# A change to a kernel

A Trainium2 kernel in raw Bass. Each change is traced through the code before it is run; then its result is given, and at the end why.

## The inputs

From the reference program:

~~~python
D_MODEL = 1024
BATCH = 1
SEQ = 256
DEPTH = 2
CTX_LEN = 256
GRID_W = 64
N_EVEN = (DEPTH + 1) // 2
N_ODD = DEPTH // 2
A_GROUPS = 4
A_GROUP_DIM = 128
A_WIDTH = A_GROUPS * A_GROUP_DIM
A_CHUNK = 128
B_HEADS = 4
B_HEAD_DIM = 128
B_WIDTH = B_HEADS * B_HEAD_DIM
B_CONV = 3
GDN_CHUNK = 64
AB_SPLITS = (A_WIDTH, 2 * A_WIDTH, 2 * A_WIDTH + 3 * B_WIDTH, 2 * A_WIDTH + 4 * B_WIDTH,
             2 * A_WIDTH + 4 * B_WIDTH + 2 * B_HEADS)
AB_IN = 2 * A_WIDTH + 4 * B_WIDTH + 4 * B_HEADS
AB_MIX = A_WIDTH + B_WIDTH
C_HEADS = 8
C_NOPE = 128
C_ROPE = 64
C_VDIM = 128
C_Q_LORA = 384
C_KV_LORA = 256
C_IN = C_Q_LORA + C_KV_LORA + C_ROPE
Q_BLOCK = 128
ROPE_THETA = 10000.0
D_FF = 2816
FFN_CONV = 3
EPS = 1e-6
DEPTH_2 = 1
HEAD_DIM = 64
MIX_WIDTH = D_MODEL
N_HEADS_A = (MIX_WIDTH // 2) // HEAD_DIM
N_HEADS_B = (MIX_WIDTH // 2) // HEAD_DIM
D_NOPE = HEAD_DIM
D_ROPE = HEAD_DIM // 2
KV_RANK = 2 * HEAD_DIM
V_DIM = HEAD_DIM
IDX_HEADS = 8
IDX_DIM = HEAD_DIM
TOPK_MAX = 256
def setup_inputs(seed=0):
    out = dict(first_inputs(seed))
    for name, value in second_inputs(seed + 1).items():
        if name != "x":
            out[name + "_2"] = value
    return out
def setup_inputs(seed=0):
    import zlib
    import numpy as np
    out = dict(_drawn_inputs(seed))
    spreads = {}
    factors = {'a_ln_g': 5.429,
     'a_ln_b': 7.828,
     'b_norm_g': 3.759,
     'mla_q_norm_g': 8.0,
     'mla_kv_norm_g': 4.925,
     'kv_norm_g_2': 8.0,
     'norm_cross_g_2': 8.0,
     'norm_mem_g_2': 8.0,
     'norm_mlp_g_2': 9.67,
     'norm_final_g_2': 7.434}
    for name, (base, spread) in spreads.items():
        noise = np.random.default_rng([zlib.crc32(name.encode()), seed]).standard_normal(out[name].shape)
        drawn = base * np.exp(spread * noise) if base else spread * noise
        out[name] = __import__('jax').numpy.asarray(drawn.astype(out[name].dtype))
    for name, factor in factors.items():
        out[name] = (out[name] * factor).astype(out[name].dtype)
    return out
~~~

## The kernel

This version passes the check below. Parts that the changes do not touch are left out, as marked.

~~~python
# ... lines 1 to 3 stand in the diff
P = 128
D = 1024
KC = D // P
SEQ = 256
T2 = 2 * SEQ
D_FF = 2816
FC = D_FF // P
D_FF_2 = 4096
HEADS = 4
EPS = 1e-6
NEG = -1e30
# ... lines 15 to 20 left out
COL_AT = {}
_n = 0
for _name, _w in COLS:
    COL_AT[_name] = _n
# ... lines 25 to 31 left out
for _name, _w in GDN_TABLES:
# ... lines 33 to 36 left out
for _name, _w in LATE_TABLES:
# ... lines 38 to 43 left out
B0, T0 = {}, {}
_b = _t = 0
for _name, _nb, _nt in STAGES:
    B0[_name], T0[_name] = _b, _t
# ... lines 48 to 50 left out
NORMS = [("n1_0", 8, T2), ("n2_0", 8, T2), ("n1_1", 8, T2), ("cq", 3, SEQ), ("ckv", 2, T2), ("mem", 8, SEQ), ("n2_1", 8, SEQ), ("mix", 8, SEQ),
         ("final1", 8, SEQ), ("kv2", 1, SEQ), ("cross", 8, SEQ), ("mlp", 8, SEQ), ("final2", 8, SEQ)]
NORM_I = {n: i for i, (n, _, _) in enumerate(NORMS)}
SPLIT = {"n1_0", "n2_0", "n1_1", "cq", "ckv", "n2_1", "mix", "cross", "mem", "mlp"}
# ... lines 55 to 64 stand in the diff
A_ALL = 96
# ... lines 66 to 71 left out
    cum = [j <= i, j >= i]
# ... lines 73 to 118 left out
        m, _, k, _ = b.shape
# ... lines 120 to 184 left out
DONE_BLOCK, DONE_TILE = {}, {}
# ... lines 186 to 214 left out
def two_blocks_kernel(nc, x_in, mem_in, a_head, a_stream, cond_rows, w_stream, cols, gdn_tables, late_tables, ident, ws_t, bs_row, ln_rows, w_uk, w_uv, out):
    F32, F32R = mybir.dt.float32, mybir.dt.float32r
    ALU, ACT, AXES = mybir.AluOpType, mybir.ActivationFunctionType, mybir.AxisListType
    ds = bass.ds
    ctx = ExitStack()
    with ctx:
# ... lines 221 to 223 left out
        def place(name, shape, dt=F32):
            size = 4
            for s in shape[1:]:
                size *= s
            size = -(-size // 32) * 32
            t = nc.alloc_sbuf_tensor_at(name, shape, dt, offset=cursor[0])
            cursor[0] += size
            assert cursor[0] <= end, (name, cursor[0] - end)
            return t
# ... lines 233 to 237 left out
        X = place("x", [P, KC, T2])
        C = place("cols_sb", [P, NCOLS])
        MOD = place("mod", [P, 2, 6, KC, 2])
        GM = place("gains", [P, 2, 2, KC, 2])
        ID = place("ident_sb", [P, P])
        ONES = place("ones", [P, P])
        STD = place("std", [P, T2])
        SM = place("small", [P, 72])
        XP = place("conv_in", [P, 2, 2, SEQ + 2])
        tmp_at = cursor[0]
        TMP = place("tmp", [P, KC, T2])
# ... lines 249 to 256 left out
        C1 = place("conv_mid", [P, 2, T2])
        SG = place("silu_g", [P, T2])
        A32 = place("act", [P, T2])
# ... lines 260 to 264 left out
        GA = place("gate_a", [40, T2])
# ... lines 266 to 272 stand in the diff
        WS = place("ws_sb", [P, 4, P])
        BS = place("bs_sb", [1, 512])
        decay_at = cursor[0]
        DT = place("decay", [P, 2, HEADS, P])
        ER = place("exp_cum", [P, 2, HEADS, P])
        cursor[0] = decay_at
        VN = place("v_new", [P, 2, HEADS, P])
        SD = place("state_decayed", [P, 2, HEADS, P])
# ... lines 281 to 285 left out
        QKV = place("qkv", [P, 12, T2])
        UV = place("uv", [P, 8, T2])
        GATE = place("gate", [P, 4, T2])
# ... lines 289 to 298 stand in the diff
        CB0 = place("cond_rows0", [P, 2, D])
# ... lines 300 to 307 left out
        S = place("state", [P, 2, HEADS, P])
# ... lines 309 to 314 left out
        KBG = place("k_beta_g", [P, 4, HEADS, P])
        KD = place("k_decay", [P, 4, HEADS, P])
# ... lines 317 to 343 left out
        IX = place("index", [P, 2, SEQ])
        RL = place("relu", [P, 2, SEQ])
        AM = place("top_mask", [P, 2, SEQ])
        WE = place("w_eff", [P, 2, 8])
# ... lines 348 to 355 left out
        QC = place("cross_q", [P, 8, SEQ])
# ... lines 357 to 365 left out
        PB = place("probs", [P, 3, T2])
# ... lines 367 to 375 left out
        def lead(name):
            return 2 if B0[name] < B0["in1"] else 3
# ... lines 378 to 381 left out
        PL = [ctx.enter_context(nc.psum_tensor(f"proj{i}", [P, 512], F32)) for i in range(2)]
        BK = [ctx.enter_context(nc.psum_tensor(f"bank{i}", [P, 512], F32)) for i in range(6)]
# ... lines 384 to 389 left out
        def col(name, j=0):
            return C[:, COL_AT[name] + j:COL_AT[name] + j + 1]
        def gtab(name, j=0, w=P):
            return GTAB[:, GDN_AT[name] + j * w:GDN_AT[name] + (j + 1) * w]
        def ltab(name, j=0, w=SEQ):
            return LTAB[:, LATE_AT[name] + j * w:LATE_AT[name] + (j + 1) * w]
        def sem(name):
# ... lines 397 to 402 stand in the diff
        w_high, w_low, pe_done, tile_out, a_used = map(sem, ("w_high_ready", "w_low_ready", "pe_done", "tile_out", "a_used"))
        cond_ready, mod_ready, init, m_sum, m_rows, m_acc = map(
            sem, ("cond_ready", "mod_ready", "init", "m_sum", "m_rows", "m_acc"))
        rows_in = [sem(f"rows_in{i}") for i in range(2)]
# ... lines 407 to 413 stand in the diff
        sc_w, sc_v, sc_s, sc_state, sc_o, sc_out, sc_sd = ([sem(f"{n}{d}") for d in range(2)] for n in (
# ... lines 415 to 417 left out
        A = {n: sem(n) for n in names}
# ... lines 419 to 434 left out
        CRS = Layer("cross", 4, 2, 2, 32, 12, 256 ** -0.5)
        LAT = slice(SEQ, T2)
        CTX = slice(0, SEQ)
# ... lines 438 to 453 left out
        def chunk_tile(k, d):
            return k if d == 0 else 1 - k
# ... lines 456 to 463 left out
        GATES, UV_AT, GATE_AT = 12, 13, 21
        ROWS_AT = {17: 0, 19: 1, 21: 2, 23: 3}
        def rows_banks(st, q):
            return ROWS[0] if st == 0 else ROWS[q % 2]
        def squared(j):
            return (SQQ if j < 4 else SQK)[:, j % 4, :]
# ... lines 470 to 491 left out
        def _(pe):
# ... lines 493 to 501 left out
            def tile(n, t, x, width, off=0):
                weights(n, off)
                free_bank(t, off)
                for k in range(KC):
                    w = slice(k * P, (k + 1) * P)
                    last = mm3(PL[t % 2][:, 0:width], wh(n)[:, w], wl(n)[:, w], HH[:, k, x], HL[:, k, x], k == 0, k == KC - 1)
                last.then_inc(pe_done, 1)
# ... lines 509 to 522 left out
            def h_ready(name):
                return lambda k: (n_lo, NORM_S0[name] + k + 1)
# ... lines 525 to 536 left out
            def norm_spread(name):
                pe.wait_ge(n_std, NORM_I[name] + 1)
                for t in range(NORMS[NORM_I[name]][2] // P):
                    last = mm(BK[0][:, t * P:(t + 1) * P], STD[:, 8 + t:9 + t].to_broadcast([P, P]), ID[:], start=True, stop=True)
                last.then_inc(n_bc, 1)
            def norm(name):
                norm_sum(name)
                norm_spread(name)
# ... lines 545 to 555 left out
            for m in range(A_FIRST):
                pe.wait_ge(m_rows, m // 4 + 1)
                nc.tensor.transpose(BK[1][:, 2 * m:2 * m + 2], MR[0:2, m // 4, m % 4 * P:(m % 4 + 1) * P], ID[0:2, 0:2]).then_inc(a_used, 1)
            norm_spread("n1_0")
# ... lines 560 to 592 stand in the diff
                for h in range(HEADS):
                    mm(bank(2 + 2 * tl, 4, P)[:, h, :], QKV[:, 4 + h, tok], QKV[:, 4 + h, tok], start=True, stop=True)
                    last = mm(bank(3 + 2 * tl, 4, P)[:, h, :], QKV[:, 4 + h, tok], QKV[:, h, tok], start=True, stop=True)
# ... lines 596 to 612 stand in the diff
                        o = BK[5][:, 0:64].rearrange("p (t d r) -> p t d r", t=4, d=2)[:, :, d, :]
                        g = GTOK[:, :, 4 * d:4 * d + 4]
                        mm(o[:, :, 0:4], gtab("cum", d), g, start=True, stop=True)
# ... lines 616 to 629 stand in the diff
            def values_keys(st, k):
                if k in TURNS[st]:
                    tl = TURNS[st].index(k)
                    tok = slice(st * SEQ + tl * P, st * SEQ + (tl + 1) * P)
                    if tl:
                        pe.wait_ge(G["gv_vb"], 2 * (2 * st + tl))
                        pe.wait_ge(G["gv_k"], 2 * (2 * st + tl))
# ... lines 637 to 654 left out
            def spatial_products(k):
                if 4 <= k < 8:
                    t = k - 4
                    pe.wait_ge(ws_in, 48)
                    pe.wait_ge(G["ln_v"], t + 1)
                    if t >= 2:
                        pe.wait_ge(G["sp_y"], t - 1)
                    mm(PL[t % 2][:], ONES[0:1, :], BS[:], start=True, stop=False)
# ... lines 663 to 684 left out
            for st in range(2):
                if st:
# ... lines 687 to 689 left out
                    for q in range(4):
                        rows(1, q)
                        if q < 2:
                            key_products(1, q)
                pe.wait_ge(G["gb_at"], 4 * st + 3)
                def first_product(k):
                    lev, q = LEVELS[k]
                    b, at = k % 2, NSTEP * st
# ... lines 698 to 810 left out
            def down(layer, ah, al, width):
# ... lines 812 to 831 left out
                else:
# ... lines 833 to 841 stand in the diff
                    for s in range(4):
                        tile(B0[name] + s, T0[name] + s, x, width, 4 * i)
# ... lines 844 to 1002 left out
            for b in range(4):
                moving("in2_v", HH, HL, SEQ, (b,), 2, 4)
# ... lines 1005 to 1011 stand in the diff
# ... lines 1012 to 1036 left out
            pe.wait_ge(tile_out, T0["out2"] + 2)
# ... lines 1038 to 1053 left out
            for a in range(DSA.n + 3):
                pair_step(DSA, a, dsa_scores, dsa_values)
                if a >= 6 and a % 2 == 0:
# ... lines 1057 to 1064 stand in the diff
                mm(o[:, 0:SEQ], QC[:, 2 * h, q], KCR[:, 2 * h, :], start=True, stop=False)
                return mm(o[:, 0:SEQ], QC[:, 2 * h + 1, q], KCR[:, 2 * h + 1, :], start=False, stop=True)
            def cross_values(h, qt, pt):
# ... lines 1068 to 1070 left out
                        last = mm(o[:, c, qt * P:(qt + 1) * P], VC[:, k, h * 256 + c * P:h * 256 + (c + 1) * P], pt[:, k, :], start=(k == 0), stop=(k == 1))
# ... lines 1072 to 1079 stand in the diff
# ... lines 1080 to 1093 left out
        def _(sp):
# ... lines 1095 to 1143 left out
                    next_w(B0["in1"] + s, 4 * i)
# ... lines 1145 to 1151 stand in the diff
        def _(pool):
# ... lines 1153 to 1168 left out
            pool.wait_ge(gdn_in, 16)
# ... lines 1170 to 1176 stand in the diff
                nc.gpsimd.tensor_tensor(q_decayed(st, q), QKV[:, 0:HEADS, tok], ER[:, z % 2, :, :], ALU.mult).then_inc(G["gb_q"], 1)
# ... lines 1178 to 1194 left out
                        nc.gpsimd.tensor_tensor(CT[:, b, :, :], AT[:, q, :, :], mask, ALU.mult).then_inc(G["lv_ct"], 1)
# ... lines 1196 to 1211 left out
            pool.wait_ge(n_lo, NORM_S0["n2_0"] + KC)
            pool.dma_start(CB1[:], cond_rows).then_inc(rows_in[1], 16)
# ... lines 1214 to 1220 stand in the diff
            pool.wait_ge(tile_out, T0["dn1"] + KC + 2)
# ... lines 1222 to 1233 left out
        QCF = QC[:].rearrange("p a b -> p (a b)")
        QKVF = QKV[:].rearrange("p a b -> p (a b)")
        XF = X[:].rearrange("p a b -> p (a b)")
        MODF = MOD[:].rearrange("p a b c d -> p (a b c d)")
        NORM_OUT = {"cq": (CQH, CQL), "ckv": (CKH, CKL)}
        def norm_src(name, k):
# ... lines 1240 to 1247 left out
            return X[:, k, :] if NORMS[NORM_I[name]][2] == T2 else X[:, k, LAT]
# ... lines 1249 to 1255 stand in the diff
        @block.scalar
        def _(act):
            f = nc.scalar.activation
            steps = [0]
            def link(ins):
                steps[0] += 1
                ins.then_inc(act_step, 1)
                act.wait_ge(act_step, steps[0])
            def split(n, off=0):
                if n >= NBLK:
                    return
                act.wait_ge(w_landed[n % 4], 16 * (n // 4 + 1) + 4 * off)
                if n >= 2:
                    act.wait_ge(pe_done, DONE_BLOCK[slot_before(n)] + off)
                f(wh(n), RAW[:, n % 4, :], ACT.Copy).then_inc(w_high, 1)
            def done(t, off=0):
                act.wait_ge(pe_done, DONE_TILE[t] + off)
            def norm_start(name):
                i = NORM_I[name]
                f(SM[:, 32 + i:33 + i], col("one"), ACT.Sqrt)
# ... lines 1276 to 1282 stand in the diff
            def norm_root(name):
                i = NORM_I[name]
                width = NORMS[i][2]
                features = {"cq": 384, "ckv": 256, "kv2": 128}.get(name, D)
                act.wait_ge(n_ss, i + 1)
                for t in range(width // P):
                    last = f(STD[:, t:t + 1], SUMS[t][:, 0:1], ACT.Sqrt, scale=1.0 / features, bias=col("eps"))
                last.then_inc(n_root, 1)
            def norm_high(name, some=None):
                _, nch, width = NORMS[NORM_I[name]]
# ... lines 1293 to 1299 stand in the diff
                        for x, s in streams(name):
# ... lines 1301 to 1307 left out
            def norm(name, ready):
                norm_start(name)
                for k in range(NORMS[NORM_I[name]][1]):
                    square(name, k, ready(k))
                norm_end(name)
            def chunk_squares(name, k, ready):
                if name == "final1":
                    act.wait_ge(*ready)
                    f(squares("mix", k), norm_src("mix", k), ACT.Square, scale=col("final1", k)).then_inc(n_sq, 1)
# ... lines 1317 to 1329 stand in the diff
                act.wait_ge(conv_done, cv + k + 1 + per * it)
                n = width // SEQ
                f(XP[:, k % 2, 0:n, 1:SEQ + 1], PL[t % 2][:, 0:width].rearrange("p (s t) -> p s t", s=n), ACT.Copy)
                f(C1[:, k % 2, 0:width], PL[t % 2][:, 0:width], ACT.Identity, scale=C[:, ds(taps + 3 * k + 1 + 3 * per * it, 1)]).then_inc(tile_out, 1)
# ... lines 1334 to 1349 left out
            f(CB0[:], CB0[:], ACT.Silu).then_inc(cond_ready, 1)
# ... lines 1351 to 1362 stand in the diff
                act.wait_ge(G["g_rows"], 1)
# ... lines 1364 to 1368 left out
                f(SM[0:8, 4:5], C[0:8, COL_AT["a_log"]:COL_AT["a_log"] + 1], ACT.Exp)
# ... lines 1370 to 1406 stand in the diff
# ... lines 1407 to 1438 left out
            for st in range(2):
# ... lines 1440 to 1453 left out
                act.wait_ge(G["gb_q"], 4 * st + 4)
# ... lines 1455 to 1461 stand in the diff
            act.wait_ge(G["on_y"], 1)
            f(HH[:, 4:8, CTX], QKV[:, 8:12, CTX], ACT.Copy).then_inc(G["on_hi"], 1)
# ... lines 1464 to 1508 left out
            def project(name, evac, loops=2):
                with act.Fori(0, loops) as i:
                    for s in range(4):
                        split(B0[name] + s + lead(name), 4 * i)
                        evac(s, i)
            def copy_to(name, flat, width):
                def evac(s, i):
                    done(T0[name] + s, 4 * i)
                    f(flat[:, ds(s * width + 4 * width * i, width)], PL[(T0[name] + s) % 2][:, 0:width], ACT.Copy).then_inc(tile_out, 1)
                return evac
# ... lines 1519 to 1560 left out
            def attend(ly, out_bank, out_chunks):
                for a in range(ly.steps):
                    w = ly.kt * P
                    if a < ly.n:
                        r = a % 3
# ... lines 1566 to 1572 stand in the diff
# ... lines 1573 to 1629 left out
            square("kv2", 0, (tile_out, T0["in2"] + LAT_KV + 3))
# ... lines 1631 to 1642 left out
            for j in range(SIDE):
# ... lines 1644 to 1659 left out
                if j >= DIL_AT:
                    pair_step(DIL, j - DIL_AT, lambda e: BK[4 + e][:].rearrange("p (c q) -> p c q", c=2), lambda h, e: h[:, 4 + 2 * e:6 + 2 * e, LAT])
# ... lines 1662 to 1680 stand in the diff
            v = nc.vector
            steps = [0]
            def link(ins):
                steps[0] += 1
                ins.then_inc(dve_step, 1)
                dve.wait_ge(dve_step, steps[0])
            def low(n, off=0):
                if n >= NBLK:
                    return
                dve.wait_ge(w_high, n + 1 + off)
                v.tensor_tensor(wl(n), RAW[:, n % 4, :], wh(n), ALU.subtract).then_inc(w_low, 1)
# ... lines 1692 to 1705 left out
            def norm(name):
                i = NORM_I[name]
# ... lines 1708 to 1714 stand in the diff
# ... lines 1715 to 1738 left out
                v.tensor_tensor(gain, C[:, COL_AT["final1"]:COL_AT["final1"] + KC], C[:, COL_AT["mix"]:COL_AT["mix"] + KC], ALU.mult)
# ... lines 1740 to 1792 left out
            with dve.Fori(0, 3) as i:
                for s in range(4):
# ... lines 1795 to 1824 stand in the diff
                    last = v.tensor_tensor(AT[x, q, :, :], keys_[x, :, x], dt[x, :, x], ALU.mult)
                last.then_inc(G["gb_at"], 1)
                x, y = first_half(q), last_half(q)
                v.tensor_tensor(AX[x, tl, :, :], keys_[x, :, y], dt[x, :, y], ALU.mult).then_inc(G["gb_ax"], 1)
            v.memset(GT[:], 0.0).then_inc(G["g_rows"], 1)
            for t in range(GATES, 24):
# ... lines 1831 to 1834 left out
                    v.tensor_scalar(GT[0:8, :], GA[0:8, :], SM[0:8, 4:5], -1.0, ALU.mult, ALU.mult).then_inc(G["g_soft"], 1)
                if t == 14:
# ... lines 1837 to 1854 stand in the diff
# ... lines 1855 to 1992 left out
            def project(name, width=None, gate=None, loops=2):
                with dve.Fori(0, loops) as i:
                    for s in range(4):
                        if width:
                            add(name, s, gate, width, i, 4)
                        low(B0[name] + s + lead(name), 4 * i)
# ... lines 1999 to 2096 left out
            def attend(ly, out_bank, out_chunks):
                for a in range(ly.steps):
                    w = ly.kt * P
                    if a < ly.n:
# ... lines 2101 to 2107 stand in the diff
                        dve.wait_ge(A["at_p"], ly.a0 + p + 1)
# ... lines 2109 to 2121 left out
                    v.tensor_scalar(SA[:, 1, r, :], SA[:, 0, r, :], -1.0, None, ALU.mult).then_inc(A["at_m"], 1)
# ... lines 2123 to 2148 left out
                    v.scalar_tensor_tensor(x, x, col("final1", k), BK[0][:, LAT], ALU.mult, ALU.mult).then_inc(n_xn, 1)
# ... lines 2150 to 2169 left out
            for j in range(SIDE):
# ... lines 2171 to 2189 left out
                if j >= DIL_AT:
                    pair_step(DIL, j - DIL_AT, lambda e: BK[4 + e][:].rearrange("p (c q) -> p c q", c=2), lambda h, e: h[:, 4 + 2 * e:6 + 2 * e, LAT],
# ... lines 2192 to 2223 stand in the diff
    import concourse.bacc as bacc
# ... lines 2225 to 2233 left out
~~~

## The check

Each version is built for the chip and then run in the instruction-level simulator with its race detector on. The run must end, and the outputs must be finite and agree with the reference within bounds. A version can fail by a data race, a semaphore race, a deadlock, NaN or inf, wrong values, a read of memory that it has not written, or a refusal by the build. The simulator fills memory that was never written with NaN and refuses most reads of bytes that still belong to an earlier tile.

## Change 1, to the kernel above

~~~diff
--- before.py
+++ after.py
@@ -1,3 +1,4 @@
+import math
 from contextlib import ExitStack
 import concourse.bass as bass
 from concourse import mybir
@@ -55,10 +56,13 @@
 MODULATED = {"n1_0": (0, 0), "n2_0": (0, 3), "n1_1": (1, 0), "n2_1": (1, 3)}
 SUMMED = ("n1_0", "n2_0", "n1_1", "n2_1", "mix", "final1", "cross", "mlp", "final2")
 EARLY = KC - 2
+UNSCALED = ("cross", "mlp")
+NORM_X0 = {}
 NORM_C0, NORM_S0 = {}, {}
 _c = _s = 0
 for _name, _nc, _ in NORMS:
     NORM_C0[_name], NORM_S0[_name] = _c, _s
+    NORM_X0[_name] = _c - sum(n for m, n, _ in NORMS[:NORM_I[_name]] if m in UNSCALED)
     _c += _nc
     _s += _nc if _name in SPLIT else 0
 A_FIRST = 16
@@ -266,7 +270,6 @@
         GB = place("gate_b", [40, T2])
         GT = place("gate_t", [40, T2])
         SQQ = place("q_squares", [P, 4, T2])
-        L2 = place("qk_lengths", [P, 2, 32])
         cursor[0] = tmp_at
         CT = place("lev_ct", [P, 2, HEADS, 64])
         M1 = place("lev_m1", [P, 2, HEADS, 64])
@@ -289,10 +292,12 @@
         GTAB = place("gdn_tab", [P, NGDN])
         GTOK = place("g_tok", [P, 4, 40])
         GC = place("g_cum", [P, 4, 2, 8])
-        EG = place("e_cum", [P, 4, 2, HEADS])
-        EK = place("e_rest", [P, 4, 2, HEADS])
-        BE = place("beta_e", [P, 4, 2, HEADS])
-        GEND = place("g_end", [P, 2, 2, HEADS])
+        L2 = place("qk_lengths", [P, 4, 8])
+        LR = place("qk_log_factors", [P, 4, 8])
+        RP = place("log_rows", [P, 4, 2, HEADS])
+        CP = place("log_cols", [P, 4, 2, HEADS])
+        EX = place("factors", [P, 4, 4, 2, HEADS])
+        BE, EK, BR, GE = (EX[:, i, :, :, :] for i in range(4))
         inverse_at = cursor[0]
         WT = place("w_t", [P, 4, HEADS, P])
         cursor[0] = inverse_at
@@ -397,6 +402,7 @@
             return ctx.enter_context(nc.semaphore(name))
         cols_in, x_ready, gdn_in, ws_in, late_in, uk_in, mem_ready, out_done = map(
             sem, ("cols_in", "x_ready", "gdn_in", "ws_in", "late_in", "uk_in", "mem_ready", "out_done"))
+        dn_scaled = sem("dn_scaled")
         a_first = [sem(f"a_first{i}") for i in range(4)]
         w_landed = [sem(f"w_landed{i}") for i in range(4)]
         a_landed = [sem(f"a_landed{i}") for i in range(2)]
@@ -407,7 +413,7 @@
         n_sq, n_early, n_ss, n_root, n_std, n_bc, n_xn, n_hi, n_lo = map(sem, ("n_sq", "n_early", "n_ss", "n_root", "n_std", "n_bc", "n_xn", "n_hi", "n_lo"))
         conv_mid, conv_done, silu_done, act_done, act_hi, act_lo = map(sem, ("conv_mid", "conv_done", "silu_done", "act_done", "act_hi", "act_lo"))
         dve_step, act_step = sem("dve_step"), sem("act_step")
-        names = ("l2_sq l2_ss l2_root l2_std l2_bc l2_done g_rows g_in g_soft g_tr g_tok g_cs g_cum g_exp gb_r gb_d gb_e gb_at gb_ax gb_q gb_k "
+        names = ("l2_sq l2_ss l2_log g_fac g_rows g_in g_soft g_tr g_tok g_cs g_cum g_exp gb_r gb_d gb_e gb_at gb_ax gb_q gb_k "
                  "gv_t gv_vb gv_k u_zero lv_ct lv_m lv_m1 lv_x lv_u lv_tu uw_ready u_out w_out on_sq on_ss on_root on_std on_bc on_n on_y on_hi y_b "
                  "vt_t vt_out ln_mean ln_sq ln_std ln_r ln_n ln_g ln_v sp_s sp_y sp_hi y_a").split()
         G = {n: sem(n) for n in names}
@@ -560,33 +566,27 @@
             first_tiles("in0", slice(0, T2), T2, h_ready("n1_0"))
             for s in (2, 3):
                 tile(s, s, slice(0, T2), T2)
-            with pe.Fori(1, 3) as i:
-                for s in range(4):
-                    tile(s, s, slice(0, T2), T2, 4 * i)
             def lengths(j):
                 pe.wait_ge(G["l2_sq"], j + 1)
                 for t in range(4):
                     last = mm(BK[4][:, 8 * t + j:8 * t + j + 1], squared(j)[:, t * P:(t + 1) * P], ONES[:, 0:1], start=True, stop=True)
                 last.then_inc(G["l2_ss"], 1)
-            def inverse_lengths(some):
-                pe.wait_ge(G["l2_std"], 1)
-                for j in some:
-                    if j >= 4:
-                        pe.wait_ge(G["l2_done"], j - 3)
-                    for t in range(4):
-                        last = mm(BK[1 + j % 4][:, t * P:(t + 1) * P], L2[:, 1, 8 * t + j:8 * t + j + 1].to_broadcast([P, P]), ID[:], start=True, stop=True)
-                    last.then_inc(G["l2_bc"], 1)
+            for t in range(4, GATES):
+                tile(t, t, slice(0, T2), T2)
+                lengths(t - 4)
             def rows(st, q):
                 tl, d, z = q // 2, q % 2, 4 * st + q
                 tt = 2 * st + tl
                 if st == 0 and q:
                     pe.wait_ge(G["gb_at"], z)
+                    pe.wait_ge(G["gb_e"], 2 * z)
                 elif q >= 2:
                     pe.wait_ge(G["gb_at"], z - 1)
+                    pe.wait_ge(G["gb_e"], 2 * z - 2)
                 sums, betas = rows_banks(st, q)
                 for h in range(HEADS):
-                    mm(sums[:, h * P:(h + 1) * P], GTOK[:, tt, 4 * d + h:4 * d + h + 1].to_broadcast([P, P]), gtab("cum", d), start=True, stop=True)
-                    last = mm(betas[:, h * P:(h + 1) * P], GTOK[:, tt, 32 + 4 * d + h:33 + 4 * d + h].to_broadcast([P, P]), ID[:], start=True, stop=True)
+                    mm(sums[:, h * P:(h + 1) * P], RP[:, tt, d, h:h + 1].to_broadcast([P, P]), ID[:], start=True, stop=True)
+                    last = mm(betas[:, h * P:(h + 1) * P], BR[:, tt, d, h:h + 1].to_broadcast([P, P]), ID[:], start=True, stop=True)
                 last.then_inc(G["gb_r"], 1)
             def key_products(st, tl):
                 tok = slice(st * SEQ + tl * P, st * SEQ + (tl + 1) * P)
@@ -596,17 +596,12 @@
                 last.then_inc(G["gb_k"], 1)
             for t in range(GATES, 25):
                 tile(t, t, slice(0, T2), T2)
-                if t == 12:
-                    for j in range(4):
-                        lengths(j)
                 if t == 13:
                     pe.wait_ge(G["g_soft"], 1)
                     for x in range(4):
                         last = nc.tensor.transpose(BK[0][:, 40 * x:40 * x + 40], GT[0:40, x * P:(x + 1) * P], ID[0:40, 0:40])
                     last.then_inc(G["g_tr"], 1)
                 if t == 14:
-                    for j in range(4, 8):
-                        lengths(j)
                     pe.wait_ge(G["g_tok"], 1)
                     pe.wait_ge(gdn_in, 16)
                     for d in range(2):
@@ -616,14 +611,12 @@
                         last = mm(o[:, :, 4:8], ONES[:], g, start=True, stop=True)
                     last.then_inc(G["g_cs"], 1)
                 if t == 15:
-                    inverse_lengths(range(4))
+                    pe.wait_ge(silu_done, 8)
+                    key_products(0, 0)
                 if t == 16:
-                    inverse_lengths(range(4, 8))
-                if t == 17:
-                    pe.wait_ge(G["l2_done"], 8)
                     pe.wait_ge(G["g_cum"], 1)
-                    for tl in range(2):
-                        key_products(0, tl)
+                    key_products(0, 1)
+                    pe.wait_ge(G["g_fac"], 1)
                 if t in ROWS_AT:
                     rows(0, ROWS_AT[t])
             pe.wait_ge(tile_out, 27)
@@ -833,9 +826,11 @@
                     with pe.Fori(0, 2) as i:
                         for m in range(4):
                             one(m, i, 4, m == 0)
-            def project(name, x, width, ready=None, loops=2):
+            def project(name, x, width, ready=None, loops=2, beside=None):
                 if ready:
                     first_tiles(name, x, width, ready)
+                    if beside:
+                        norm_sum(beside)
                     for s in (2, 3):
                         tile(B0[name] + s, T0[name] + s, x, width)
                 with pe.Fori(1 if ready else 0, loops) as i:
@@ -1005,7 +1000,7 @@
                 if b == 0:
                     norm_spread("kv2")
                 if b == 2:
-                    pe.wait_ge(n_xn, NORM_C0["kv2"] + 1)
+                    pe.wait_ge(n_xn, NORM_X0["kv2"] + 1)
                     for qt in range(2):
                         last = nc.tensor.transpose(BK[5][:, qt * P:(qt + 1) * P], PJ[:, LAT_KV, qt * P:(qt + 1) * P], ID[:])
                     last.then_inc(A["ct_t"], 1)
@@ -1057,8 +1052,8 @@
                     dsa_out((a - 6) // 2)
             dsa_out(3)
             project("out2", LAT, SEQ, lambda k: (A["at_y"], DSA.e0 + 2))
-            norm("cross")
-            project("xq", LAT, SEQ, h_ready("cross"))
+            project("xq", CTX, SEQ, h_ready("cross"), beside="cross")
+            pe.wait_ge(n_std, NORM_I["cross"] + 1)
             pe.wait_ge(tile_out, T0["xo"] + 2)
             def cross_scores(h, qt, o):
                 q = slice(qt * P, (qt + 1) * P)
@@ -1072,8 +1067,8 @@
                 return last
             attend(CRS, cross_scores, cross_values)
             project("xo", LAT, SEQ, lambda k: (A["at_y"], CRS.e0 + k // 2 + 1))
-            norm("mlp")
-            project("up2", LAT, SEQ, h_ready("mlp"), 8)
+            project("up2", CTX, SEQ, h_ready("mlp"), 8, beside="mlp")
+            norm_spread("mlp")
             def down2(i):
                 for m in range(2):
                     t = T0["dn2"] + m
@@ -1145,7 +1140,7 @@
             for s in range(left // 4 * 4, left):
                 next_w(B0["in1"] + s)
             for k in range(0, KC, 4):
-                sp.wait_ge(n_xn, NORM_C0["final2"] + k + 4)
+                sp.wait_ge(n_xn, NORM_X0["final2"] + k + 4)
                 sp.dma_start(out[:, k:k + 4, :], X[:, k:k + 4, LAT]).then_inc(out_done, 16)
             sp.wait_ge(out_done, 32)
         @block.gpsimd
@@ -1170,7 +1165,7 @@
             def decayed(st, q):
                 tl, z = q // 2, 4 * st + q
                 tok = slice(st * SEQ + tl * P, st * SEQ + (tl + 1) * P)
-                pool.wait_ge(G["gb_e"], 2 * z + 1)
+                pool.wait_ge(G["gb_e"], 2 * z + 2)
                 if q % 2:
                     pool.wait_ge(G["gb_q"], z)
                     pool.wait_ge(G["gb_k"], 2 * st + tl + 1)
@@ -1214,7 +1209,7 @@
             sum_early("n1_1")
             pool.wait_ge(tile_out, T0["dn0"] + KC + 2)
             pool.dma_start(LTAB[:], late_tables).then_inc(late_in, 16)
-            pool.wait_ge(n_xn, NORM_C0["n1_1"] + 8)
+            pool.wait_ge(n_xn, NORM_X0["n1_1"] + 8)
             pool.dma_start(X[:, :, CTX], mem_in).then_inc(mem_ready, 16)
             sum_early("n2_1")
             sum_early("mix", "final1")
@@ -1249,7 +1244,7 @@
         def norm_dst(name, k, low):
             if name in NORM_OUT:
                 return NORM_OUT[name][low][:, k, :]
-            x = CTX if name == "mem" else LAT if NORMS[NORM_I[name]][2] == SEQ else slice(0, T2)
+            x = CTX if name in ("mem", *UNSCALED) else LAT if NORMS[NORM_I[name]][2] == SEQ else slice(0, T2)
             return (HL if low else HH)[:, k, x]
         def streams(name):
             return [(CTX, 0), (LAT, 1)] if NORMS[NORM_I[name]][2] == T2 else [(CTX, 1)]
@@ -1276,7 +1271,7 @@
                 if NORM_S0[name]:
                     act.wait_ge(n_lo, NORM_S0[name])
                 if i:
-                    act.wait_ge(n_xn, NORM_C0[name])
+                    act.wait_ge(n_xn, NORM_X0[name])
             def square(name, k, ready):
                 act.wait_ge(*ready)
                 f(squares(name, k), norm_src(name, k), ACT.Square).then_inc(n_sq, 1)
@@ -1293,7 +1288,7 @@
                 if name not in SPLIT:
                     return
                 for k in some or range(nch):
-                    act.wait_ge(n_xn, NORM_C0[name] + k + 1)
+                    act.wait_ge(n_xn, NORM_X0[name] + k + 1)
                     if name in MODULATED:
                         layer, part = MODULATED[name]
                         act.wait_ge(mod_ready, {"n1_0": 1, "n2_0": 2}.get(name, 3))
@@ -1317,13 +1312,16 @@
                 square(name, k, ready)
             def residuals(name, per, then):
                 norm_start("mix" if then == "final1" else then)
-                for m in range(KC):
+                for m in range(KC + 1):
                     if m:
+                        if then in UNSCALED:
+                            act.wait_ge(tile_out, T0[name] + m + 2)
+                            f(norm_dst(then, m - 1, 0), X[:, m - 1, LAT], ACT.Identity, scale=col(then, m - 1)).then_inc(n_hi, 1)
                         chunk_squares(then, m - 1, (tile_out, T0[name] + m + 2))
-                    for k in range(per):
-                        split(B0[name] + per * m + k + lead(name))
-                chunk_squares(then, KC - 1, (tile_out, T0[name] + KC + 2))
-                if then != "final1":
+                    if m < KC:
+                        for k in range(per):
+                            split(B0[name] + per * m + k + lead(name))
+                if then != "final1" and then not in UNSCALED:
                     norm_end(then)
             def conv_in(t, k, cv, taps, width, it=0, per=0):
                 act.wait_ge(pe_done, DONE_TILE[t] + per * it)
@@ -1351,12 +1349,14 @@
             for j in range(2):
                 f(SM[:, j:j + 1], col("one"), ACT.Copy).then_inc(tile_out, 1)
             norm_high("n1_0")
-            with act.Fori(0, 3) as i:
-                for s in range(4):
-                    split(s + 2, 4 * i)
-                    conv_in(s, s, 0, COL_AT["bconv"], T2, i, 4)
-                    act.wait_ge(conv_done, s + 3 + 4 * i)
-                    f(QKVF[:, ds(s * T2 + 4 * T2 * i, T2)], C1[:, s % 2, :], ACT.Silu).then_inc(silu_done, 1)
+            for t in range(GATES):
+                split(t + 2)
+                conv_in(t, t, 0, COL_AT["bconv"], T2)
+                act.wait_ge(conv_done, t + 3)
+                f(QKV[:, t, :], C1[:, t % 2, :], ACT.Silu).then_inc(silu_done, 1)
+                if t < 8:
+                    act.wait_ge(silu_done, t + 1)
+                    f(squared(t), QKV[:, t, :], ACT.Square).then_inc(G["l2_sq"], 1)
             act.wait_ge(silu_done, 12)
             def gate_rows():
                 done(GATES)
@@ -1370,37 +1370,27 @@
                 f(GB[0:8, :], GB[0:8, :], ACT.Ln, bias=C[0:8, COL_AT["one"]:COL_AT["one"] + 1]).then_inc(G["g_in"], 1)
             def prelim_exp(st, q):
                 z = 4 * st + q
-                act.wait_ge(G["gb_r"], z + 1)
+                act.wait_ge(G["gb_d"], z + 1)
+                f(DT[:, z % 2, :, :], DT[:, z % 2, :, :], ACT.Exp).then_inc(G["gb_e"], 1)
                 if z >= 2:
-                    act.wait_ge(G["gb_at"], z - 1)
                     act.wait_ge(G["gb_q"], z - 1)
                 f(ER[:, z % 2, :, :], rows_banks(st, q)[0][:].rearrange("p (a b) -> p a b", a=HEADS), ACT.Exp).then_inc(G["gb_e"], 1)
-                act.wait_ge(G["gb_d"], z + 1)
-                f(DT[:, z % 2, :, :], DT[:, z % 2, :, :], ACT.Exp).then_inc(G["gb_e"], 1)
             for t in range(GATES, 25):
                 if t < 24:
                     split(t + 2)
                 if t == GATES:
-                    for j in range(4):
-                        f(squared(j), QKV[:, j, :], ACT.Square).then_inc(G["l2_sq"], 1)
                     gate_rows()
+                    act.wait_ge(G["l2_ss"], 8)
+                    f(L2[:].rearrange("p t j -> p (t j)"), BK[4][:, 0:32], ACT.Ln, bias=col("eps")).then_inc(G["l2_log"], 1)
                 elif t < GATE_AT:
                     done(t)
                     f(UV[:, t - UV_AT, :], PL[t % 2][:], ACT.Gelu).then_inc(tile_out, 1)
                 else:
                     done(t)
                     f(GATE[:, t - GATE_AT, :], PL[t % 2][:], ACT.Silu).then_inc(tile_out, 1)
-                if t == 13:
-                    for j in range(4, 8):
-                        f(squared(j), QKV[:, j, :], ACT.Square).then_inc(G["l2_sq"], 1)
-                if t == 14:
-                    act.wait_ge(G["l2_ss"], 8)
-                    f(L2[:, 0, :], BK[4][:, 0:32], ACT.Sqrt, bias=col("eps")).then_inc(G["l2_root"], 1)
                 if t == 15:
                     act.wait_ge(G["g_cum"], 1)
-                    f(EG[:], GC[:, :, :, 0:4], ACT.Exp).then_inc(G["g_exp"], 1)
-                    act.wait_ge(G["g_cum"], 2)
-                    f(EK[:], EK[:], ACT.Exp).then_inc(G["g_exp"], 1)
+                    f(EX[:], EX[:], ACT.Exp).then_inc(G["g_exp"], 1)
                 if t in ROWS_AT:
                     prelim_exp(0, ROWS_AT[t])
             split(26)
@@ -1455,7 +1445,7 @@
                 for d in range(2):
                     act.wait_ge(sc_state[d], n)
                     for h in range(HEADS):
-                        last = f(SD[:, d, h, :], S[:, d, h, :], ACT.Copy, scale=GEND[:, d, chunk_tile(k, d), h:h + 1])
+                        last = f(SD[:, d, h, :], S[:, d, h, :], ACT.Copy, scale=GE[:, 2 * st + chunk_tile(k, d), d, h:h + 1])
                     last.then_inc(sc_sd[d], 1)
             for t in range(4):
                 f(HH[:, 0:4, t * P:(t + 1) * P], UV[:, 0:4, t * P:(t + 1) * P], ACT.Copy).then_inc(G["sp_hi"], 1)
@@ -1566,7 +1556,7 @@
                         act.wait_ge(A["at_m"], ly.a0 + a + 1)
                         if ly.a0 + a >= 3:
                             act.wait_ge(A["at_t"], ly.a0 + max(0, a - 2))
-                        f(PB[:, r, 0:w], ly.banks[r][:, 0:w], ACT.Exp, scale=ly.scale, bias=SM[:, 20 + r:21 + r], accum_out=SM[:, 24 + r:25 + r]).then_inc(A["at_p"], 1)
+                        f(PB[:, r, 0:w], ly.banks[r][:, 0:w], ACT.Exp, scale=STD[:, 10 + a % 2:11 + a % 2] if ly is CRS else ly.scale, bias=SM[:, 20 + r:21 + r], accum_out=SM[:, 24 + r:25 + r]).then_inc(A["at_p"], 1)
                     if 2 <= a < ly.n + 2:
                         p = a - 2
                         act.wait_ge(A["at_t"], ly.a0 + p + 1)
@@ -1662,19 +1652,30 @@
             for a in range(DSA.steps):
                 pair_step(DSA, a, lambda e: PL[e][:].rearrange("p (c q) -> p c q", c=2), lambda h, e: h[:, e:e + 3:2, LAT])
             residuals("out2", 1, "cross")
-            project("xq", copy_to("xq", QCF, SEQ))
+            for s in range(8):
+                split(B0["xq"] + s + lead("xq"))
+                done(T0["xq"] + s)
+                f(QC[:, s, :], PL[(T0["xq"] + s) % 2][:, 0:SEQ], ACT.Copy).then_inc(tile_out, 1)
+                if s == 4:
+                    norm_root("cross")
             attend(CRS, lambda e: BK[4 + e % 2][:, 0:512].rearrange("p (c q) -> p c q", c=2), lambda h, e: h[:, 2 * e:2 * e + 2, LAT])
             residuals("xo", 1, "mlp")
             AHF2 = AH2[:].rearrange("p a b -> p (a b)")
-            with act.Fori(0, 8) as i:
+            def up2_tile(s, i):
+                split(B0["up2"] + s + lead("up2"), 4 * i)
+                t = T0["up2"] + s
+                done(t, 4 * i)
+                act.wait_ge(act_lo, 2 * FC + s - 1 + 4 * i)
+                f(C1[:, s % 2, 0:SEQ], PL[t % 2][:, 0:SEQ], ACT.Relu).then_inc(tile_out, 1)
+                act.wait_ge(tile_out, t + 3 + 4 * i)
+                f(AHF2[:, ds(s * SEQ + 4 * SEQ * i, SEQ)], C1[:, s % 2, 0:SEQ], ACT.Square).then_inc(act_hi, 1)
+            for s in range(4):
+                up2_tile(s, 0)
+                if s == 1:
+                    norm_root("mlp")
+            with act.Fori(1, 8) as i:
                 for s in range(4):
-                    split(B0["up2"] + s + lead("up2"), 4 * i)
-                    t = T0["up2"] + s
-                    done(t, 4 * i)
-                    act.wait_ge(act_lo, 2 * FC + s - 1 + 4 * i)
-                    f(C1[:, s % 2, 0:SEQ], PL[t % 2][:, 0:SEQ], ACT.Relu).then_inc(tile_out, 1)
-                    act.wait_ge(tile_out, t + 3 + 4 * i)
-                    f(AHF2[:, ds(s * SEQ + 4 * SEQ * i, SEQ)], C1[:, s % 2, 0:SEQ], ACT.Square).then_inc(act_hi, 1)
+                    up2_tile(s, i)
             residuals("dn2", 4, "final2")
         @block.vector
         def _(dve):
@@ -1708,7 +1709,7 @@
                 _, nch, width = NORMS[i]
                 if name != "n1_0":
                     norm_factor(name)
-                dve.wait_ge(n_bc, i + 1)
+                dve.wait_ge(n_bc, i if name == "final2" else i + 1)
                 layer, part = MODULATED.get(name, (0, 0))
                 def low_part(k):
                     dve.wait_ge(n_hi, NORM_S0[name] + k + 1)
@@ -1795,30 +1796,20 @@
                     low(s + 2, 4 * i)
                     conv(s, s, 0, COL_AT["bconv"], T2, i, 4)
                     mod_tile(s, CB0, PROD0, 4 * i)
-            def over_lengths(some):
-                for j in some:
-                    dve.wait_ge(G["l2_bc"], j + 1)
-                    factor = BK[1 + j % 4][:]
-                    if j < 4:
-                        ins = v.scalar_tensor_tensor(QKV[:, j, :], QKV[:, j, :], P ** -0.5, factor, ALU.mult, ALU.mult)
-                    else:
-                        ins = v.tensor_tensor(QKV[:, j, :], QKV[:, j, :], factor, ALU.mult)
-                    ins.then_inc(G["l2_done"], 1)
             def decays(st, q):
                 tl, d, z = q // 2, q % 2, 4 * st + q
-                dve.wait_ge(G["gb_e"], 2 * z + 1)
+                dve.wait_ge(G["gb_r"], z + 1)
                 if z >= 2:
-                    dve.wait_ge(G["gb_at"], z - 1)
+                    dve.wait_ge(G["gb_ax"], z - 1)
                 for h in range(HEADS):
-                    last = v.scalar_tensor_tensor(DT[:, z % 2, h, :], rows_banks(st, q)[0][:, h * P:(h + 1) * P], GC[:, 2 * st + tl, d, h:h + 1], gtab("neg", d), ALU.subtract, ALU.add)
+                    last = v.scalar_tensor_tensor(DT[:, z % 2, h, :], rows_banks(st, q)[0][:, h * P:(h + 1) * P], CP[:, 2 * st + tl, d, h:h + 1], gtab("neg", d), ALU.subtract, ALU.add)
                 last.then_inc(G["gb_d"], 1)
             def triangles(st, q):
                 tl, d, z = q // 2, q % 2, 4 * st + q
                 dt = DT[:, z % 2, :, :]
-                dve.wait_ge(G["gb_e"], 2 * z + 2)
+                dve.wait_ge(G["gb_e"], 2 * z + 1)
                 dve.wait_ge(G["gb_k"], 2 * st + tl + 1)
                 v.tensor_tensor(ATT[:, q, :, :], bank(3 + 2 * tl, 4, P), dt, ALU.mult)
-                v.tensor_copy(GEND[:, d, tl, :], ER[:, z % 2, :, P - 1 if d == 0 else 0])
                 link(v.tensor_tensor(dt, dt, rows_banks(st, q)[1][:].rearrange("p (a b) -> p a b", a=HEADS), ALU.mult))
                 keys_ = bank(2 + 2 * tl, 4, P)
                 for x in HALVES:
@@ -1837,18 +1828,24 @@
                     dve.wait_ge(G["g_tr"], 1)
                     v.tensor_copy(GTOK[:], BK[0][:, 0:160].rearrange("p (t r) -> p t r", t=4)).then_inc(G["g_tok"], 1)
                 if t == 15:
-                    dve.wait_ge(G["l2_root"], 1)
-                    v.reciprocal(L2[:, 1, :], L2[:, 0, :]).then_inc(G["l2_std"], 1)
+                    cum, total = GC[:, :, :, 0:4], GC[:, :, :, 4:8]
+                    by_q, by_k = (LR[:, :, 4 * i:4 * i + 4].unsqueeze(2).to_broadcast([P, 4, 2, HEADS]) for i in range(2))
+                    dve.wait_ge(G["l2_log"], 1)
+                    v.tensor_scalar(LR[:, :, 0:4], L2[:, :, 0:4], math.log(P), -0.5, ALU.add, ALU.mult)
+                    v.tensor_scalar(LR[:, :, 4:8], L2[:, :, 4:8], -0.5, None, ALU.mult)
                     dve.wait_ge(G["g_cs"], 1)
-                    v.tensor_copy(GC[:], BK[5][:, 0:64].rearrange("p (t d r) -> p t d r", t=4, d=2)).then_inc(G["g_cum"], 1)
-                    dve.wait_ge(G["g_cum"], 1)
-                    v.tensor_tensor(EK[:], GC[:, :, :, 4:8], GC[:, :, :, 0:4], ALU.subtract).then_inc(G["g_cum"], 1)
-                    over_lengths(range(4))
+                    link(v.tensor_copy(GC[:], BK[5][:, 0:64].rearrange("p (t d r) -> p t d r", t=4, d=2)))
+                    v.tensor_tensor(RP[:], cum, by_q, ALU.add)
+                    link(v.tensor_tensor(CP[:], cum, by_k, ALU.subtract))
+                    v.tensor_tensor(BE, cum, by_k, ALU.add)
+                    v.tensor_tensor(EK, total, CP[:], ALU.subtract)
+                    v.tensor_copy(GE, total)
+                    v.tensor_tensor(BR, by_k, by_q, ALU.subtract).then_inc(G["g_cum"], 1)
                 if t == 16:
-                    over_lengths(range(4, 8))
+                    beta = GTOK[:, :, 32:40].rearrange("p t (d h) -> p t d h", d=2)
                     dve.wait_ge(G["g_exp"], 1)
-                    link(v.tensor_tensor(BE[:], EG[:], GTOK[:, :, 32:40].rearrange("p t (d h) -> p t d h", d=2), ALU.mult))
-                    dve.wait_ge(G["g_exp"], 2)
+                    v.tensor_tensor(BE, BE, beta, ALU.mult)
+                    v.tensor_tensor(BR, BR, beta, ALU.mult).then_inc(G["g_fac"], 1)
                     dve.wait_ge(gdn_in, 16)
                 if t in ROWS_AT:
                     decays(0, ROWS_AT[t])
@@ -2101,7 +2098,10 @@
                         r = a % 3
                         dve.wait_ge(A["at_s"], ly.a0 + a + 1)
                         link(v.tensor_reduce(SM[:, 16 + r:17 + r], ly.banks[r][:, 0:w], AXES.X, ALU.max))
-                        v.tensor_scalar(SM[:, 20 + r:21 + r], SM[:, 16 + r:17 + r], -ly.scale, None, ALU.mult).then_inc(A["at_m"], 1)
+                        if ly is CRS:
+                            v.tensor_scalar(SM[:, 20 + r:21 + r], SM[:, 16 + r:17 + r], STD[:, 10 + a % 2:11 + a % 2], -1.0, ALU.mult, ALU.mult).then_inc(A["at_m"], 1)
+                        else:
+                            v.tensor_scalar(SM[:, 20 + r:21 + r], SM[:, 16 + r:17 + r], -ly.scale, None, ALU.mult).then_inc(A["at_m"], 1)
                     if 1 <= a <= ly.n:
                         p = a - 1
                         r = p % 3
@@ -2192,32 +2192,62 @@
                               lambda qt: ltab("dneg", qt))
             for a in range(DSA.steps):
                 pair_step(DSA, a, lambda e: PL[e][:].rearrange("p (c q) -> p c q", c=2), lambda h, e: h[:, e:e + 3:2, LAT], lambda qt: AM[:, qt, :])
-            project("out2", SEQ)
-            norm("cross")
-            project("xq")
+            def unscaled(name, then):
+                for m in range(KC + 1):
+                    if m < KC:
+                        add(name, m, None, SEQ)
+                        low(B0[name] + m + lead(name))
+                    if m:
+                        dve.wait_ge(n_hi, NORM_S0[then] + m)
+                        v.scalar_tensor_tensor(norm_dst(then, m - 1, 1), X[:, m - 1, LAT], col(then, m - 1), norm_dst(then, m - 1, 0), ALU.mult, ALU.subtract).then_inc(n_lo, 1)
+            unscaled("out2", "cross")
+            for s in range(8):
+                low(B0["xq"] + s + lead("xq"))
+                if s == 5:
+                    dve.wait_ge(n_root, NORM_I["cross"] + 1)
+                    link(v.reciprocal(STD[:, 8:10], STD[:, 0:2]))
+                    v.tensor_scalar(STD[:, 10:12], STD[:, 8:10], CRS.scale, None, ALU.mult).then_inc(n_std, 1)
+            dve.wait_ge(n_std, NORM_I["cross"] + 1)
             attend(CRS, lambda e: BK[4 + e % 2][:, 0:512].rearrange("p (c q) -> p c q", c=2), lambda h, e: h[:, 2 * e:2 * e + 2, LAT])
-            project("xo", SEQ)
-            norm("mlp")
+            unscaled("xo", "mlp")
             ahf, alf = AH2[:].rearrange("p a b -> p (a b)"), AL2[:].rearrange("p a b -> p (a b)")
-            with dve.Fori(0, 8) as i:
+            def up2_tile(s, i):
+                low(B0["up2"] + s + lead("up2"), 4 * i)
+                dve.wait_ge(tile_out, T0["up2"] + s + 3 + 4 * i)
+                square = TMP[:, 3 + s % 2, CTX]
+                v.tensor_tensor(square, C1[:, s % 2, 0:SEQ], C1[:, s % 2, 0:SEQ], ALU.mult).then_inc(act_done, 1)
+                dve.wait_ge(act_done, 2 * FC + s + 1 + 4 * i)
+                dve.wait_ge(act_hi, 2 * FC + s + 1 + 4 * i)
+                o = ds(s * SEQ + 4 * SEQ * i, SEQ)
+                v.tensor_tensor(alf[:, o], square, ahf[:, o], ALU.subtract).then_inc(act_lo, 1)
+            for s in range(4):
+                up2_tile(s, 0)
+                if s == 1:
+                    dve.wait_ge(n_root, NORM_I["mlp"] + 1)
+                    link(v.reciprocal(STD[:, 10:12], STD[:, 0:2]))
+                    v.tensor_tensor(STD[:, 8:10], STD[:, 10:12], STD[:, 10:12], ALU.mult).then_inc(n_std, 1)
+            with dve.Fori(1, 8) as i:
                 for s in range(4):
-                    low(B0["up2"] + s + lead("up2"), 4 * i)
-                    dve.wait_ge(tile_out, T0["up2"] + s + 3 + 4 * i)
-                    half = slice(s % 2 * SEQ, (s % 2 + 1) * SEQ)
-                    v.tensor_tensor(A32[:, half], C1[:, s % 2, 0:SEQ], C1[:, s % 2, 0:SEQ], ALU.mult).then_inc(act_done, 1)
-                    dve.wait_ge(act_done, 2 * FC + s + 1 + 4 * i)
-                    dve.wait_ge(act_hi, 2 * FC + s + 1 + 4 * i)
-                    o = ds(s * SEQ + 4 * SEQ * i, SEQ)
-                    v.tensor_tensor(alf[:, o], A32[:, half], ahf[:, o], ALU.subtract).then_inc(act_lo, 1)
+                    up2_tile(s, i)
+            dve.wait_ge(n_bc, NORM_I["mlp"])
+            v.tensor_copy(TMP[:, 5, CTX], BK[0][:, CTX]).then_inc(dn_scaled, 1)
+            def add_scaled(m, i=0):
+                t = T0["dn2"] + m
+                dve.wait_ge(pe_done, DONE_TILE[t] + 8 * i)
+                dve.wait_ge(dn_scaled, m + 1 + 2 * i)
+                v.tensor_tensor(TMP[:, 6, CTX], PL[t % 2][:, CTX], TMP[:, 5, CTX], ALU.mult).then_inc(dn_scaled, 1)
+                dve.wait_ge(dn_scaled, m + 2 + 2 * i)
+                o = XF[:, ds(m * T2 + SEQ + 2 * T2 * i, SEQ)]
+                v.tensor_tensor(o, o, TMP[:, 6, CTX], ALU.add).then_inc(tile_out, 1)
             with dve.Fori(0, 3) as i:
                 for m in range(2):
                     for k in range(4):
                         low(B0["dn2"] + 4 * m + k + lead("dn2"), 8 * i)
-                    add("dn2", m, None, SEQ, i, 2)
+                    add_scaled(m, i)
             for m in (6, 7):
                 for k in range(4):
                     low(B0["dn2"] + 4 * m + k + lead("dn2"))
-                add("dn2", m, None, SEQ)
+                add_scaled(m)
             norm("final2")
 def kernel(**inputs):
     import numpy as np
~~~

### Trace

**Step 1. Inventory.**
- `import math`; `UNSCALED`, `NORM_X0`: new index for `n_xn`.
- L2 leaves the overlay; L2, LR, RP, CP, EX replace EG/EK/BE/GEND, with BE, EK, BR, GE now slices of EX.
- Semaphores: `dn_scaled`, `l2_log`, `g_fac` arrive; `l2_root l2_std l2_bc l2_done` go.
- PE: tiles 4..11 unrolled with `lengths` into BK[4]; `inverse_lengths` removed; `rows` uses RP and BR and waits on `gb_e`; key products move to t = 15 and 16.
- PE `project(..., beside)`; cross and mlp read HH/HL at CTX; cross has no spread.
- SP, Pool: `NORM_X0`; `decayed` waits `2z+2`.
- ACT: input loop unrolled with squares; Ln for L2; one Exp over EX; `prelim_exp` reordered; `residuals` writes the high part; CRS scale from STD.
- DVE: log factors, `decays`/`triangles` waits, `unscaled`, up2 through TMP[3..4], `add_scaled` through TMP[5..6].

**Step 2. The folded algebra.** With lq = -0.5(ln ssq + ln 128) and lk = -0.5 ln ssq, `RP` is cum+lq and `CP` is cum-lk. `decays` forms row RP_i minus column CP_j, so DT is exp(cum_i-cum_j)·fq_i·fk_j, which is what the raw k_j·q_i in bank 3 needs. For k·k in bank 2, multiplying by BR = exp(lk_i-lq_i)·beta_i replaces fq_i by fk_i. ER gives q its factor, BE is beta·exp(cum)·fk, and EK = exp(total-CP) = exp(total-cum)·fk. GE = exp(total) replaces the sampled ER, which now carries fq. The Ln keeps the eps bias of the old Sqrt. The values agree.

**Step 3. The unrolled input loop.** `conv_in(t, t, 0, ...)` waits `conv_done` t+1, the same as s+1+4i. ACT squares j after `act.wait_ge(silu_done, t + 1)`, its own increment. PE runs tile(4) and then waits `l2_sq` 1; at t=11 it waits 8. ACT reaches square j needing only tile j, and PE stands at tile j+4, so no cycle exists.

Do the SQQ bytes still belong to n1_0 scratch? ACT first squares after tile 0, which PE finishes only with every `h_ready("n1_0")` chunk (n_lo) in, so n1_0 is consumed. The placement of SQK is left out, so its overlay with the modulation buffers cannot be checked.

**Step 4. BK[4] and BK[5].** ACT reads BK[4][0:32] after `l2_ss` 8, giving `l2_log`. DVE at t=15 waits that, then `g_cs`, and its last instruction increments `g_cum`. `key_products(0, 1)` writes banks 4 and 5 only after `pe.wait_ge(G["g_cum"], 1)`. `key_products(0, 0)` writes 2 and 3 after `silu_done` 8, covering q and k. The removed `l2_done` wait also implied v (silu 12); `g_fac` depends on ACT's Exp, issued after `act.wait_ge(silu_done, 12)`, so that survives.

**Step 5. DVE at t=15, operands.** LR is written before the linked GC copy, so both have finished before RP reads them. `link` on CP precedes EK. BR carries `g_cum`, last in the FIFO, and ACT's in-place Exp waits it. The broadcast operand is t stride 8, d stride 0, h stride 1: three free dims, within the three-dimensional patterns that the Trainium skill's DVE scalar-operand page names for tensor_tensor. All start at partition 0. BE and BR are multiplied after `g_exp` 1; PE rows waits `g_fac` before t=17.

**Step 6. Does reordering `prelim_exp` free the row bank too soon?** Sequence for z: PE `gb_r` z+1; DVE reads sums, `gb_d`; ACT exps DT (gb_e 2z+1), then reads sums for ER (2z+2). Meanwhile DVE `triangles` reads the beta bank and the key banks, not sums, so ACT and DVE do not share a bank. For st=0, q=1 PE waits gb_at 1 and gb_e 2, which includes ER. For q=3: gb_at 3, gb_e 6. For st=1, q=2 (z=6): gb_at 5, gb_e 10, which is z=4 complete.

And st=1, q=0, which has no wait in `rows`? The old use is z=3, whose ER follows tile 23 on ACT; tile 24's evacuation is later on the same FIFO, and `pe.wait_ge(tile_out, 27)` needs it (2+25=27). That wait precedes `rows(1, 0)`.

DT slot: DVE waits `gb_ax` z-1 of its own. ER slot: ACT waits `gb_q` z-1. Pool reads ER after 2z+2. All sound.

**Step 7. Counters of the unscaled norms.** Indices: cross 10, mlp 11, final2 12. `n_bc`: ten before cross, none for cross, one for mlp, so `dve.wait_ge(n_bc, NORM_I["mlp"])` at 11 is met by it and final2 waits 12. `n_std` still increments once for each. `n_xn` loses 16 before final2, and `NORM_X0` subtracts 16. `n_hi` and `n_lo` still gain 8 each.

**Step 8. `residuals` against `unscaled`.** At m=1 ACT waits tile_out T0+3 (chunk 0 added), writes HH[0,CTX], squares, splits. DVE at m=1 adds chunk 1, calls low, then waits n_hi S0+1. ACT's split does not need n_lo, so no cycle; m=8 does chunk 7 only. X chunk m-1 is complete through tile_out then n_hi. Out2 and xo read LAT, so writing CTX early does not collide with them; earlier PE readers of CTX precede the out2 tile that ACT waits on.

**Step 9. Cross factor.** `norm_sum` follows two xq tiles; ACT's root is at s=4, DVE's at s=5, whose `low` depends on ACT's later split, so order agrees. STD[10:12] is written before `at_m`, on which ACT's Exp waits. PE waits `n_std` before scores can overwrite SUMS. The scores have queries on partitions, and the output chunk advances each two steps, so a%2 is the query tile. Positive factors commute with the max. Two pointer operands are legal for an ACTIVATE.

**Step 10. mlp and dn2.** relu(r·h)² = r²·relu(h)²; STD[8:10] is r², spread to BK[0][0:256] and copied to TMP[5]. `dn_scaled`: copy gives 1; m=0 waits 1, makes 2, waits 2; i=1, m=0 waits 3; m=6 waits 7, met by 1+6, then 8. Parity of PL and X offsets match. The TMP[6] rewrite is ordered after the previous add reads it through `low`: its `w_high` wait needs an ACT split issued after ACT waited `tile_out` for that add.

Do TMP[3..6, CTX] hold squares? `squares` is left out. If they lay in CTX, tile 0's write to TMP[3] could meet Pool's early sums, and TMP[5] would be lost to final2's squares. The printed lines do not place them there.

**Step 11. Space.** The new tables take 1,024 bytes in place of 448; growth is small.

**Step 12. Weighing.** No printed line yields a fault. The riskiest access is PE rewriting the row bank after ACT's later ER read, closed by `pe.wait_ge(G["gb_e"], 2 * z)` and tile_out 27. Remaining doubt lies in unseen overlays of SQK and squares, where a race would be the form. The forecast is a pass.

Verdict before the run: it passes the check (chance of passing: 75 in 100).

### Result

The version failed with a data race.

~~~text
PsumBankConflict: PSUM bank conflict (core 0): PE WRITE(bank0) and the earlier Activation READ(bank0) both use PSUM bank 2, partitions 0-31, and nothing orders them: the earlier instruction is Activation instruction #206 and engine PE is only synchronized with Activation instructions through #205.
Prior Instruction I-8743 : ACT Activation wait:S[gb_q]>=5 out=[dt.float32@exp_cum_81_set:[[1024, 128], [1, 512]]] in=[dt.float32@bank0_set:[[512, 128], [1, 512]], 0, 1, 0] func=ActivationFunctionType.Exp  update:S[gb_e]++1
Current Instruction I-1855 :  PE Matmult wait:S[lv_ct]>=25 out=[dt.float32@bank0_set:[[512, 64], [1, 64]]] in=[dt.float32@ident_sb_57_set:[[128, 64], [1, 64]], dt.float32@lev_ct_76_set:[[512, 64], [1, 64]]] start_tensor_calc=True stop_tensor_calc=True tile_size=(64, 64) tile_position=(0, 0) 
~~~

## Trying a fix

The message sets PE's write of bank0, waiting only `lv_ct` 25, against ACT instruction #206, which reads bank0 into `exp_cum` after `gb_q` 5. In `prelim_exp` that is z = 6, the Exp into ER; PE is ordered only through #205. Before the first product PE waits `gb_at` 4 * 1 + 3 = 7, set by `triangles` for z = 6. The change put the DT Exp first and lowered that function's wait to `2 * z + 1` = 13, so `gb_at` 7 no longer implies ER's increment, 14. Steps 6 and 12 checked only the waits in `rows`. The repair can order ER's read before `gb_at`. A wait in `triangles` before the AT products does so for every z, likely including consumers in left-out lines, and leaves ATT free to start after DT.

~~~diff
--- before.py
+++ after.py
@@ -1812,4 +1812,5 @@
                 v.tensor_tensor(ATT[:, q, :, :], bank(3 + 2 * tl, 4, P), dt, ALU.mult)
                 link(v.tensor_tensor(dt, dt, rows_banks(st, q)[1][:].rearrange("p (a b) -> p a b", a=HEADS), ALU.mult))
+                dve.wait_ge(G["gb_e"], 2 * z + 2)
                 keys_ = bank(2 + 2 * tl, 4, P)
                 for x in HALVES:
~~~

DVE now sees `gb_e` 14 before it can raise `gb_at` to 7, so PE's existing wait orders ACT #206 before the bank0 write. The same holds for z = 7 and for state 0. No cycle arises: ER of z needs `gb_q` z - 1, and `triangles` already required that Exp before the change. No count or space changes. The remaining risk is a later fault in the cross, mlp or dn2 parts, which this race hid. Chance of passing: 73 in 100.

The patched version passed the check.

The pass bears out the missing order: `gb_at` again implies ER's Exp; the patched version was not run on a chip. It cures the race and keeps the Exp swap and ATT's early start, but DVE's AT and AX products, which do not read ER, now wait for it. The `gb_e` waits in `rows` become redundant. "Steps 6 and 12 checked only the waits in `rows`" is false: both also cite `tile_out` 27. "The same holds for z = 7 and for state 0" holds for DVE's side only: ER of each z now comes before its own `gb_at`. The printed PE wait is for `gb_at` 7 in state 1 and 3 in state 0, which does not reach ER of z = 7 or z = 3. In state 0 `tile_out` 27 covers z = 3; what orders PE after ER of z = 7 would stand in left-out lines.

## Why change 1 failed

The deciding rule, from the Trainium skill's PSUM page and the message, is that two engines touching one bank and quadrant need an order. Before the change `triangles` waited `2 * z + 2`, so `gb_at` carried the end of the read of the sums bank. That page reports collision errors and wrong read data on a chip when such accesses overlap, so the missing order is a real hazard there.

The trace in hindsight. Step 6 asked the right question and tested only one writer. It checked `rows` and ended "All sound", assuming that PE's next write to a row bank always comes from `rows`. No step visited `pe.wait_ge(G["gb_at"], 4 * st + 3)`, printed unchanged just before `first_product`.

The clue was in the diff: `rows` received a `gb_e` wait beside each `gb_at` wait, because `gb_at` no longer covered ER. This third PE wait on `gb_at` received none. The code that sets the product's destination bank is not printed, but the wait that lacks a partner is, and step 12's "No printed line yields a fault" overlooked it.

Step 12 named the right read, but neither wait that it cites as closing it covers z = 6's ER before the level products: the `gb_e` wait guards `rows`, and `tile_out` 27 covers only st = 0, where step 6's argument holds. The patched version gives `gb_at` its old meaning back, so the unchanged wait needs no partner.

To carry over. When two signalled instructions on an engine are swapped and a consumer's wait is lowered to the first, list every wait on that consumer's own semaphore, unchanged ones included, and check whether it stood for the completion of the instruction now second.
